# A change to a kernel

A Trainium2 kernel in Tile for eight cores. Each change is traced through the code before it is run; then its result is given, and at the end why.

## The inputs

From the reference program:

~~~python
D_MODEL = 1024
BATCH = 1
SEQ = 256
DEPTH = 1
HEAD_DIM = 64
NSA_HEADS = 8
NSA_KV_GROUPS = 2
NSA_HPG = NSA_HEADS // NSA_KV_GROUPS
NSA_WIDTH = NSA_HEADS * HEAD_DIM
NSA_KV_COLS = NSA_KV_GROUPS * HEAD_DIM
FOX_HEADS = 8
FOX_WIDTH = FOX_HEADS * HEAD_DIM
CMP_BLOCK = 32
CMP_STRIDE = 16
CMP_HIDDEN = 256
SEL_BLOCK = 64
SEL_TOPN = 16
SEL_Q_BLOCK = 32
WINDOW = 512
Q_BLOCK = 128
N_EXPERTS = 32
TOP_K = 4
D_FF = D_MODEL
SWIGLU_LIMIT = 7.0
SWIGLU_ALPHA = 1.702
RMS_EPS = 1e-6
NEG_INF = -1e30
FORCED_SCORE = 1e9
S1 = NSA_WIDTH
S2 = S1 + 6 * NSA_KV_COLS
S3 = S2 + 3 * NSA_HEADS
S4 = S3 + 3 * FOX_WIDTH
S5 = S4 + FOX_HEADS
D_IN = S5 + 2 * D_MODEL
kernel_name = 'hybrid_nsa_fox_moe_block'
~~~

The reference program's inputs, by name, type and shape, before any split over the cores:

~~~text
x: bfloat16 [1, 256, 1024]
g_attn: bfloat16 [1, 1024]
w_in: bfloat16 [1, 1024, 4896]
qn_nsa: bfloat16 [1, 64]
kn_cmp: bfloat16 [1, 64]
kn_sel: bfloat16 [1, 64]
kn_win: bfloat16 [1, 64]
pos_cmp_k: bfloat16 [1, 32, 64]
w_ck1: bfloat16 [1, 2048, 256]
b_ck1: bfloat16 [1, 256]
w_ck2: bfloat16 [1, 256, 64]
b_ck2: bfloat16 [1, 64]
pos_cmp_v: bfloat16 [1, 32, 64]
w_cv1: bfloat16 [1, 2048, 256]
b_cv1: bfloat16 [1, 256]
w_cv2: bfloat16 [1, 256, 64]
b_cv2: bfloat16 [1, 64]
b_nsa_gate: bfloat16 [1, 24]
qn_fox: bfloat16 [1, 64]
kn_fox: bfloat16 [1, 64]
b_forget: bfloat16 [1, 8]
w_up_nsa: bfloat16 [1, 512, 1024]
w_up_fox: bfloat16 [1, 512, 1024]
b_merge: bfloat16 [1, 2048]
w_out: bfloat16 [1, 1024, 1024]
g_mlp: bfloat16 [1, 1024]
w_router: bfloat16 [1, 1024, 32]
b_router: bfloat16 [1, 32]
w_e_gate: bfloat16 [1, 32, 1024, 1024]
b_e_gate: bfloat16 [1, 32, 1024]
w_e_up: bfloat16 [1, 32, 1024, 1024]
b_e_up: bfloat16 [1, 32, 1024]
w_e_down: bfloat16 [1, 32, 1024, 1024]
b_e_down: bfloat16 [1, 32, 1024]
~~~

## The kernel

This version passes the check below.

~~~python
import contextlib
import numpy as np
import ml_dtypes
from concourse import bass, mybir
BF = mybir.dt.bfloat16
F32 = mybir.dt.float32
F16 = mybir.dt.float16
ALU = mybir.AluOpType
ACT = mybir.ActivationFunctionType
AX = mybir.AxisListType
FOUR = ("core_b", "hbm")
ALL8 = ("core_a", "core_b", "hbm")
GROUPS = [list(range(8))]
D, T, H, DH = 1024, 256, 8, 64
NE, LE = 32, 4
CAP = 64
S1, S2, S3, S4, S5 = 512, 1280, 1304, 2840, 2848
NEG = -1e30
NW1 = 8
NW2 = 6
PACE = 4
NCMP = 15
W = [2, 4, 3, 4]
FILL = [6, 5, 2]
KW = [6, 16, 8, 6, 2, 0]
NTAB = 384 + 2 * NCMP
def input_shard_spec():
    e = (None, ALL8, None, None)
    return {
        "w_e_gate": e,
        "w_e_up": e,
        "w_e_down": e,
        "b_e_gate": (None, ALL8, None),
        "b_e_up": (None, ALL8, None),
        "b_e_down": (None, ALL8, None),
        "w_router": (None, ALL8, None),
        "w_ck1": (None, None, FOUR),
        "w_cv1": (None, None, FOUR),
        "b_ck1": (None, FOUR),
        "b_cv1": (None, FOUR),
        "w_ck2": (None, FOUR, None),
        "w_cv2": (None, FOUR, None),
        "w_up_nsa": (None, None, ALL8),
        "w_up_fox": (None, None, ALL8),
        "w_out": (None, None, ALL8),
    }
def _head_rows():
    rows = np.zeros((H, 128, H + 3), np.float32)
    for h in range(H):
        rows[h, :, h] = 1.0
        rows[h, :, H] = 2.0 ** (-(h + 1.0))
        rows[h, :, H + 1] = (h + 1) % 2
        rows[h, :, H + 2] = h % 2
    return rows.astype(ml_dtypes.bfloat16)
def kernel(tc, ins, outs):
    nc = tc.nc
    I = {k: v[0] for k, v in ins.items()}
    out = outs[0][0]
    x, w_in = I["x"], I["w_in"]
    tabs = nc.inline_tensor(_head_rows(), name="head_rows")
    pid_sp = nc.sync.partition_id()
    grp_sp = pid_sp // 4
    st = contextlib.ExitStack()
    with st:
        cst = st.enter_context(tc.sbuf_pool(name="cst", bufs=1))
        ps = st.enter_context(tc.psum_pool(name="ps", bufs=1))
        wpool = st.enter_context(tc.sbuf_pool(name="wexp", bufs=NW1))
        pa_stack = contextlib.ExitStack()
        pap = pa_stack.enter_context(tc.sbuf_pool(name="pa", bufs=1))
        KEEP = {"identb", "uub", "onesb", "sel12", "ball", "xeT", "sel", "selT", "ws", "iota", "rs2", "col", "hot", "xs", "mg", "oT", "yT", "at", "wup", "wo",
                "x1", "h2", "oall", "yall", "aall", "xcT", "gwc", "brf", "plog", "plall", "mhalf", "mone", "call", "cpart"}
        def P(shape, dtype, tag, bufs=4):
            return ps.tile(shape, dtype, name=tag, tag=tag, bufs=bufs)
        def S(shape, dtype, name, tag=None):
            return (cst if name in KEEP else pap).tile(shape, dtype, name=name, tag=tag or name)
        V, A, G, PE = nc.vector, nc.scalar, nc.gpsimd, nc.tensor
        rows = S([19, 128], BF, "rows")
        ball = S([128, D], BF, "ball")
        onesf = S([128, 128], F32, "onesf")
        identf = S([128, 128], F32, "identf")
        mhalf = S([128, 8], F32, "mhalf")
        V.memset(onesf[:], 1.0)
        mone = S([128, 2], F32, "mone")
        V.memset(mone[:], -1.0)
        V.memset(mhalf[:], -0.5)
        V.memset(rows[:], 0.0)
        G.affine_select(identf[:], onesf[:], [[1, 128]], ALU.is_equal, 0.0, base=0, channel_multiplier=-1)
        Q = nc.sync
        def wcols(dst, col, n):
            Q.dma_start(out=dst, in_=w_in[:, bass.ds(col, n)].rearrange("(k p) f -> p k f", p=128))
        def row8(nm):
            return I[nm].rearrange("(k p) -> k p", p=128)
        xs = S([128, 2, D], BF, "xs")
        rowg = S([1, D], BF, "rowg")
        wA = S([128, 8, 320], BF, "wA")
        gcols = S([128, 32], BF, "gcols")
        gall = S([128, 8, 32], BF, "gall")
        wC = S([128, 8, 32], BF, "wC")
        wM = S([128, 8, 256], BF, "wM")
        gb = S([128, 32], BF, "gb")
        hotb = S([128, 11], BF, "hotb")
        pos = S([16, 128], BF, "pos")
        w1 = S([128, 16, 64], BF, "w1")
        w2 = S([128, 64], BF, "w2")
        b2 = S([16, 2, 64], BF, "b2")
        wup = S([128, 8, 128], BF, "wup")
        wo = S([128, 8, 128], BF, "wo")
        wr = S([128, 32], BF, "wr")
        brt = S([128, 32], BF, "brt")
        def load(dst, src):
            Q.dma_start(out=dst, in_=src)
        G.dma_start(out=gb[:, 0:24], in_=I["b_nsa_gate"].unsqueeze(0).broadcast_to([128, 24]))
        G.dma_start(out=gb[:, 24:32], in_=I["b_forget"].unsqueeze(0).broadcast_to([128, 8]))
        small = []
        for i, (nm0, nm1) in enumerate([("qn_nsa", "qn_fox"), ("kn_sel", "kn_fox"), ("kn_win", None), ("kn_cmp", None)]):
            small.append((rows[i : i + 1, 0:64], I[nm0].unsqueeze(0)))
            if nm1:
                small.append((rows[i : i + 1, 64:128], I[nm1].unsqueeze(0)))
        small.append((rows[10:18, :], row8("g_mlp")))
        late = [
            (b2[:, 0, :], I["b_ck2"].unsqueeze(0).broadcast_to([16, 64])),
            (b2[:, 1, :], I["b_cv2"].unsqueeze(0).broadcast_to([16, 64])),
            (wr[:], I["w_router"]),
            (brt[:], I["b_router"].unsqueeze(0).broadcast_to([128, 32])),
        ]
        order_a = contextlib.ExitStack()
        order_b = contextlib.ExitStack()
        order_b.enter_context(tc.manual_schedule(engines={mybir.EngineType.PE}))
        order_a.enter_context(tc.manual_schedule(engines=set(mybir.ALL_ENGINES) - {mybir.EngineType.PE}))
        load(xs[:, 0, :], x[0:128, :])
        load(rowg[:], I["g_attn"].unsqueeze(0))
        first = S([1, 1], F32, "first")
        A.activation(first[:], onesf[0:1, 0:1], ACT.Square)
        A.dma_start(out=xs[:, 1, :], in_=x[128:256, :])
        A.dma_start(out=wo[:], in_=I["w_out"].rearrange("(p k) c -> p k c", k=8))
        A.dma_start(out=wup[64:128], in_=I["w_up_fox"].rearrange("(p k) c -> p k c", k=8))
        wcols(wC[:], pid_sp * 32 + S1, 32)
        load(gcols[:, 0:24], w_in[bass.ds(pid_sp * 128, 128), S2:S3])
        load(gcols[:, 24:32], w_in[bass.ds(pid_sp * 128, 128), S4:S5])
        for dst, src in [
            (0, pid_sp * 64),
            (64, pid_sp * 64 + S3),
            (128, pid_sp * 64 + (S3 + 512)),
            (192, (pid_sp % 4) * 128 + grp_sp * 64 + (S1 + 256)),
            (256, pid_sp * 64 + (S3 + 1024)),
        ]:
            wcols(wA[:, :, dst : dst + 64], src, 64)
            if dst == 64:
                load(hotb[:], tabs[bass.ds(pid_sp, 1)].rearrange("o p f -> (o p) f"))
        def compression(a):
            load(pos[:], I[f"pos_cmp_{a}"].rearrange("(j r) d -> j (r d)", r=2))
            load(w1[:], I[f"w_c{a}1"].rearrange("(j p) m -> p j m", p=128))
            load(rows[4:5, :].rearrange("o (r d) -> o r d", r=2), I[f"b_c{a}1"].unsqueeze(0).unsqueeze(0).broadcast_to([1, 2, 64]))
            for r in range(2):
                load(w2[64 * r : 64 * r + 64], I[f"w_c{a}2"])
        with tc.If(pid_sp < 4) as is_k:
            compression("k")
        with is_k.Else():
            compression("v")
        wcols(wM[:, :, 0:128], pid_sp * 128 + S5, 128)
        load(rows[8:10, :], I["b_merge"].rearrange("(j n p) -> n j p", j=2, p=128)[bass.ds(pid_sp, 1)].rearrange("o j p -> (o j) p"))
        load(rows[18:19, :], row8("g_mlp")[bass.ds(pid_sp, 1)])
        wcols(wM[:, :, 128:256], pid_sp * 128 + (S5 + D), 128)
        load(wup[0:64], I["w_up_nsa"].rearrange("(p k) c -> p k c", k=8))
        stages = [(0, "w_e_gate"), (0, "w_e_up"), (1, "w_e_gate"), (0, "w_e_down"), (1, "w_e_up"), (1, "w_e_down")]
        order = [(pr, nm, c) for pr, nm in stages for c in range(2)]
        recent = []
        wts = {}
        def prefetch(n, pool):
            for pr, nm, c in order[len(wts) // 2 : len(wts) // 2 + n]:
                for q in range(2):
                    wts[2 * pr + q, nm, c] = pool.tile([128, 8, 512], BF, name="wexp", tag="wexp")
                for h in range(2):
                    hs, ds = slice(h * 256, (h + 1) * 256), slice(c * 512 + h * 256, c * 512 + (h + 1) * 256)
                    for kh in range(2):
                        for q in range(2):
                            d = nc.sync.dma_start(
                                out=wts[2 * pr + q, nm, c][:, kh * 4 : kh * 4 + 4, hs],
                                in_=I[nm][2 * pr + q][kh * 512 : (kh + 1) * 512, ds].rearrange("(k p) f -> p k f", p=128),
                            )
                            pace = PACE if len(recent) < 88 else 2 * PACE
                            if len(recent) >= pace:
                                tc.add_manual_dep(
                                    d.ins,
                                    recent[-pace].ins.name,
                                    mybir.DependencyInfo(mybir.DependencyClass.Sync, mybir.DependencyReason.DATA),
                                    reason="pace the prefetch",
                                )
                            recent.append(d)
        prefetch(NW1 // 2, wpool)
        def bcast(dst, src, pattern, view=None):
            with tc.collective(replica_groups=GROUPS, shared_outs=[dst[:]], sems=1) as cc:
                (recv,) = cc.sems
                inc = cc.remote_dma_broadcast_einops(dst[:], src[:] if view is None else view, remote_sem=recv, **pattern)
                cc.wait_inc(recv, inc, acquire=[dst[:]])
        def rsqrt(dst, src, scale, eps):
            np_, n = dst.shape
            V.tensor_scalar(dst, src, scale, eps, ALU.mult, ALU.add)
            G.tensor_tensor(dst, dst, mhalf[0:np_, 0:n], ALU.pow)
        TT = [slice(0, 128), slice(128, 256)]
        Lo, Hi = slice(0, 64), slice(64, 128)
        uu = S([128, 384], F32, "uu")
        iota = S([128, 128], F32, "iota")
        ctab = S([128, 384], BF, "ctab")
        tab = S([128, NTAB], BF, "tab")
        tabf = S([128, NTAB], F32, "tabf")
        slope = S([128, 1], F32, "slope")
        sel12 = S([128, 12, CAP], BF, "sel12")
        score_blocks = [(0, 128, 1, 0), (128, 256, 1, -128), (384, NCMP, 16, 31), (384 + NCMP, NCMP, 16, 31 - 128)]
        def constants_0():
            G.memset(ctab[:], 0.0)
            for lo, n, step, base in score_blocks:
                G.iota(tabf[:, lo : lo + n], [[step, n]], base=base, channel_multiplier=-1, allow_small_or_imprecise_dtypes=True)
            G.affine_select(ctab[:, 0:128], ctab[:, 0:128], [[-1, 128]], ALU.is_ge, NEG, base=0, channel_multiplier=1)
            G.affine_select(ctab[:, 128:384], ctab[:, 128:384], [[-1, 256]], ALU.is_ge, NEG, base=128, channel_multiplier=1)
        def constants_1():
            G.memset(uu[:], 1.0)
            G.affine_select(uu[:], uu[:], [[1, 384]], ALU.is_ge, 0.0, base=-128, channel_multiplier=-1)
            G.iota(iota[:], [[1, 128]], base=0, channel_multiplier=0, allow_small_or_imprecise_dtypes=True)
        def constants_2():
            G.tensor_copy(slope[:], hotb[:, 8:9])
            G.tensor_scalar(tab[:], tabf[:], slope[:], None, ALU.mult)
            for lo, n, step, base in score_blocks:
                G.affine_select(tab[:, lo : lo + n], tab[:, lo : lo + n], [[-step, n]], ALU.is_ge, NEG, base=-base, channel_multiplier=1)
            for dst, src in late[0:2]:
                G.dma_start(out=dst, in_=src)
        def constants_3():
            G.memset(ball[:], 0.0)
            G.memset(sel12[:], 1.0)
            G.affine_select(sel12[:], sel12[:], [[1, 12], [0, CAP]], ALU.is_equal, 0.0, base=0, channel_multiplier=-1)
        pid_v = nc.vector.partition_id()
        identb = S([128, 128], BF, "identb")
        identh = S([128, 128], F16, "identh")
        onesb = S([128, 128], BF, "onesb")
        wide = S([128, 512], BF, "wide")
        V.memset(onesb[:], 1.0)
        V.memset(wide[:], 0.0)
        def warm(pt, n):
            for _ in range(n):
                PE.matmul(pt[:, 0:512], onesb[:], wide[:], start=True, stop=True)
        V.tensor_copy(identh[:], identf[:])
        V.tensor_copy(identb[:], identf[:])
        junk = S([128, D], BF, "junk")
        ss = S([128, 2], F32, "ss")
        rs = S([128, 2], F32, "rs")
        hn = S([128, 2, D], F16, "hn")
        hT = S([128, 8, T], F16, "hT")
        pgn = [P([128, 512], F32, "mm") for _ in range(2)]
        warm(pgn[0], W[0])
        for c in range(2):
            PE.matmul(pgn[c][:], onesb[0:1, :], rowg[:, c * 512 : (c + 1) * 512], start=True, stop=True)
        spare = P([128, 512], F32, "sm")
        warm(spare, W[1])
        for t in range(2):
            A.activation(junk[:], xs[:, t, :], ACT.Square, accum_out=ss[:, t : t + 1])
        constants_0()
        gates_in = contextlib.ExitStack()
        cc_g = gates_in.enter_context(tc.collective(replica_groups=GROUPS, shared_outs=[gall[:]], sems=1))
        for t in range(2):
            rsqrt(rs[:, t : t + 1], ss[:, t : t + 1], 1.0 / D, 1e-6)
            for c in range(2):
                V.scalar_tensor_tensor(hn[:, t, c * 512 : (c + 1) * 512], xs[:, t, c * 512 : (c + 1) * 512], rs[:, t : t + 1], pgn[c][:], ALU.mult, ALU.mult)
            if t == 0:
                constants_1()
            else:
                inc_g = cc_g.remote_dma_broadcast_einops(gall[:], gcols[:], remote_sem=cc_g.sems[0], repeat="R p f -> S p R f")
                cc_g.wait_inc(cc_g.sems[0], inc_g, acquire=[gall[:]])
                gates_in.close()
                for dst, src in small:
                    G.dma_start(out=dst, in_=src)
            ptx = P([128, 8, 128], F16, "mm")
            for k in range(8):
                PE.transpose(ptx[:, k, :], hn[:, t, k * 128 : (k + 1) * 128], identh[:])
            warm(spare, W[2 + t])
            if t == 0:
                A.copy(hT[:, :, TT[t]], ptx[:])
            else:
                A.copy(hT[:, 0:4, TT[t]], ptx[:, 0:4, :])
                V.tensor_copy(hT[:, 4:8, TT[t]], ptx[:, 4:8, :])
        ga = S([128, 2, 4, 8], F32, "ga")
        gbf = S([128, 32], F32, "gbf")
        hot = S([128, 8], F32, "hot")
        pg = P([128, 2, 32], F32, "sm")
        pk = P([128, 2, 128], F32, "mm")
        call = S([16, 8, 128], F32, "call")
        kvall = S([128, 8, 2, 64], F16, "kvall")
        cown = S([32, T], F16, "cown")
        call_c = S([32, 8, T], F16, "call_c")
        cg = S([32, 4, T], F16, "cg")
        shift = S([32, 96], F16, "shift")
        V.memset(shift[:], 0.0)
        V.tensor_copy(shift[:, 32:64], identf[0:32, 0:32])
        shares = contextlib.ExitStack()
        cc_s = shares.enter_context(tc.collective(replica_groups=GROUPS, shared_outs=[call_c[:], kvall[:], call[:]], sems=3))
        def own_columns():
            pown = P([32, T], F32, "mm")
            for k in range(8):
                PE.matmul(pown[:], wC[:, k, :], hT[:, k, :], start=(k == 0), stop=(k == 7))
            A.copy(cown[:], pown[:])
            inc = cc_s.remote_dma_broadcast_einops(call_c[:], cown[:], remote_sem=cc_s.sems[2], repeat="R p f -> S p R f")
            cc_s.wait_inc(cc_s.sems[2], inc, acquire=[call_c[:]])
        def kv_products():
            for j in range(2):
                for r in range(2):
                    for h in range(2):
                        PE.matmul(
                            pk[64 * r : 64 * r + 64, j, :],
                            shift[:, 32 - 32 * h : 96 - 32 * h],
                            cg[:, 2 * j + h].rearrange("p (i r) -> p r i", r=2)[:, r],
                            start=(h == 0),
                            stop=(h == 1),
                        )
        def gate_products(t):
            for k in range(8):
                PE.matmul(pg[:, t, :], hT[:, k, TT[t]], gall[:, k, :], start=(k == 0), stop=(k == 7))
        own_columns()
        constants_2()
        gate_products(0)
        gate_products(1)
        V.tensor_copy(gbf[:], gb[:])
        V.tensor_copy(hot[:], hotb[:, 0:8])
        gz = S([128, 2, 4], F32, "gz")
        for t in range(2):
            V.tensor_tensor(ga[:, t].rearrange("p j h -> p (j h)"), pg[:, t, :], gbf[:], ALU.add)
            V.tensor_tensor(ga[:, t], ga[:, t], hot[:].unsqueeze(1).broadcast_to([128, 4, 8]), ALU.mult)
        V.tensor_reduce(gz[:], ga[:], AX.X, ALU.add)
        lf = S([128, 2], F32, "lf")
        lfa = S([128, 2], F32, "lfa")
        fz = gz[:, :, 3]
        V.tensor_scalar(lfa[:], fz, -1.0, None, ALU.mult)
        V.tensor_tensor(lfa[:], lfa[:], fz, ALU.min)
        V.tensor_scalar(lf[:], fz, 0.0, None, ALU.min)
        gate = S([128, 2, 3], F32, "gate")
        posT = S([128, 16], F32, "posT")
        pq = P([128, 16], BF, "sm")
        PE.transpose(pq[:], pos[:], identb[0:16, 0:16])
        V.tensor_copy(posT[:], pq[:])
        blk = S([128, 2, 16, NCMP], F16, "blk")
        def blocks(r):
            pr = slice(64 * r, 64 * r + 64)
            src = pk[pr].rearrange("p j (c l) -> p j l c", c=16)
            for half in range(2):
                ls = slice(8 * half, 8 * half + 8)
                V.tensor_tensor(
                    blk[pr, :, ls, :],
                    src[:, :, :, half : half + NCMP],
                    posT[pr, ls].unsqueeze(1).unsqueeze(3).broadcast_to([64, 2, 8, NCMP]),
                    ALU.add,
                )
        qT = S([128, T], F32, "qT")
        kT = S([128, T], F32, "kT")
        kwT = S([64, T], F32, "kwT")
        own = S([128, 2, 64], F16, "own")
        kvg = S([128, 4, 2, 64], F16, "kvg")
        V.tensor_copy(cg[:], call_c[:, bass.ds(pid_v // 4 * 4, 4)])
        part_is = S([128, 2], F32, "part_is")
        V.tensor_copy(part_is[:], hotb[:, 9:11])
        vfox = S([128, 2, 64], F16, "vfox")
        qkn = S([128, 2, 3, 64], F32, "qkn")
        sq = S([128, 2, 4, 64], F32, "sq")
        ssh = S([128, 2, 4], F32, "ssh")
        prow = P([128, 20], BF, "sm")
        col = S([128, 19], F32, "col")
        pp = []
        def project(t):
            p_ = P([128, 512], F32, "mm")
            for k in range(8):
                PE.matmul(p_[:, 0:320], hT[:, k, TT[t]], wA[:, k, :], start=(k == 0), stop=(k == 7))
            pp.append(p_)
        def heads(t):
            return pp[t][:, 0:256].rearrange("p (h d) -> p h d", d=64)
        def squares(t):
            A.activation(sq[:, t], heads(t), ACT.Square)
        def scales(t):
            V.tensor_reduce(ssh[:, t], sq[:, t], AX.X, ALU.add)
            rsqrt(ssh[:, t], ssh[:, t], 1.0, 64e-6)
        def norms(t):
            V.tensor_scalar(ssh[:, t, 3:4], ssh[:, t, 3:4], part_is[:, 0:1], part_is[:, 1:2], ALU.mult, ALU.add)
            V.tensor_scalar(own[:, t, :], pp[t][:, 192:256], ssh[:, t, 3:4], None, ALU.mult)
            V.tensor_tensor(qkn[:, t], heads(t)[:, 0:3], ssh[:, t, 0:3].unsqueeze(2).broadcast_to([128, 3, 64]), ALU.mult)
        project(0)
        squares(0)
        A.activation(lfa[:], lfa[:], ACT.Exp)
        A.activation(lfa[:], lfa[:], ACT.Ln, bias=1.0)
        project(1)
        kv_products()
        squares(1)
        A.copy(vfox[:, 0, :], pp[0][:, 256:320])
        A.copy(vfox[:, 1, :], pp[1][:, 256:320])
        scales(0)
        blocks(0)
        blocks(1)
        V.tensor_tensor(lf[:], lf[:], lfa[:], ALU.subtract)
        scales(1)
        pm = P([128, 2, T], F32, "sm")
        def merge(j):
            for k in range(8):
                PE.matmul(pm[:, j, :], wM[:, k, j * 128 : (j + 1) * 128], hT[:, k, :], start=(k == 0), stop=(k == 7))
        merge(0)
        ph = P([128, NCMP], F32, "sm")
        for l in range(16):
            for j in range(2):
                PE.matmul(
                    ph[64 * j : 64 * j + 64],
                    w1[:, l, :],
                    blk[:, j, l],
                    start=(l == 0),
                    stop=(l == 15),
                )
        PE.transpose(prow[:, 0:19], rows[:], identb[0:19, 0:19])
        norms(0)
        V.tensor_copy(col[:], prow[:, 0:19])
        pc = P([1, T], F32, "sm")
        PE.matmul(pc[:], lf[:, 0:1], uu[:, 128:384], start=True, stop=False)
        PE.matmul(pc[:], lf[:, 1:2], uu[:, 0:256], start=False, stop=True)
        w2f = S([128, 128], F32, "w2f")
        G.memset(w2f[:], 0.0)
        b2f = S([16, 128], F32, "b2f")
        uub = S([128, 128], BF, "uub")
        G.tensor_copy(w2f[0:64, 0:64], w2[0:64])
        G.tensor_copy(w2f[64:128, 64:128], w2[64:128])
        z = S([128, NCMP], F32, "z")
        u = S([128, 16], F32, "u")
        V.memset(u[:], 0.0)
        uz = u[:, 0:NCMP]
        V.tensor_scalar(z[:], ph[:], col[:, 4:5], None, ALU.add)
        V.tensor_tensor(uz, z[:], z[:], ALU.mult)
        V.tensor_scalar(uz, uz, 0.044715, 1.0, ALU.mult, ALU.add)
        V.tensor_tensor(uz, uz, z[:], ALU.mult)
        norms(1)
        ncr = S([1, T], F32, "ncr")
        V.tensor_scalar(ncr[:], pc[:], -1.0, None, ALU.mult)
        inc_k = cc_s.remote_dma_broadcast_einops(kvall[:], own[:], remote_sem=cc_s.sems[0], repeat="R p t c -> S p R t c")
        G.tensor_copy(b2f[:], b2[:].rearrange("p j d -> p (j d)"))
        A.activation(uz, uz, ACT.Tanh, scale=0.7978845608028654)
        A.activation(gate[:], gz[:, :, 0:3], ACT.Tanh, scale=0.5)
        V.tensor_scalar(uz, uz, 0.5, 0.5, ALU.mult, ALU.add)
        V.tensor_tensor(uz, uz, z[:], ALU.mult)
        segs = [(slice(0, 128), 0, 1), (slice(128, 384), 1, 2)]
        pkc = P([16, 128], F32, "sm")
        pqk = P([128, 2, T], F32, "mm")
        pkv = P([64, 2, T], F16, "sm")
        sc3 = {}
        sc3[1] = P([128, 512], F32, "mm")
        def bias(br):
            if br != 1:
                sc3[br] = P([128, 512], F32, "mm")
            PE.matmul(sc3[br][:, 0:384], identb[:], (ctab if br == 3 else tab)[:, 0:384], start=True, stop=False)
        def qk_transposes(t):
            for j in range(2):
                PE.transpose(pqk[:, j, TT[t]], qkn[:, t, j : j + 2].rearrange("p h d -> p (h d)"), identf[:])
        qk_transposes(0)
        bias(1)
        bias(3)
        merge(1)
        qk_transposes(1)
        PE.matmul(pkc[:], u[:], w2f[:], start=True, stop=True)
        bias(2)
        kg = S([128, 2], F32, "kg")
        V.tensor_scalar(kg[:], col[:, 1:3], 8.0, None, ALU.mult)
        V.tensor_scalar(qT[:], pqk[:, 0, :], col[:, 0:1], None, ALU.mult)
        A.activation(kT[Hi], pqk[Hi, 1, :], ACT.Copy, scale=kg[Hi, 0:1])
        cpart = S([16, 128], F32, "cpart")
        V.tensor_copy(cpart[:], pkc[:])
        bmf = S([128, 2], F32, "bmf")
        V.tensor_scalar(bmf[:], col[:, 8:10], 0.5, None, ALU.mult)
        kcg = S([64, 1], F32, "kcg")
        V.tensor_scalar(kcg[:], col[0:64, 3:4], 8.0, None, ALU.mult)
        V.tensor_scalar(gate[:], gate[:], 0.5, 0.5, ALU.mult, ALU.add)
        V.tensor_copy(uub[:], uu[:, 127:255])
        G.affine_select(gate[:, 0, 0:1], gate[:, 0, 0:1], [[0, 1]], ALU.is_ge, 0.0, base=-31, channel_multiplier=1)
        inc_c = cc_s.remote_dma_broadcast_einops(call[:], cpart[:], remote_sem=cc_s.sems[1], repeat="R p f -> S p R f")
        cc_s.wait_inc(cc_s.sems[0], inc_k, acquire=[kvall[:]])
        cc_s.wait_inc(cc_s.sems[1], inc_c, acquire=[call[:]])
        shares.close()
        nmx = S([128, 2, 4], F32, "nmx")
        rsum = S([128, 2, 4], F32, "rsum")
        mg = S([128, 2, T], F32, "mg")
        for seg, qt, nk in segs:
            PE.matmul(sc3[3][:, seg], onesf[0:1, :], ncr[:, 0 : 128 * nk], start=False, stop=False)
        qk_of = {1: (qT[Lo], kT[Lo]), 2: (qT[Lo], kwT[Lo]), 3: (qT[Hi], kT[Hi])}
        def scores(*branches):
            for seg, qt, nk in segs:
                for br in branches:
                    qa, ka = qk_of[br]
                    PE.matmul(sc3[br][:, seg], qa[:, qt * 128 : (qt + 1) * 128], ka[:, 0 : 128 * nk], start=False, stop=(qt == 1))
        pb = {br: S([128, 384], F16, f"p{br}") for br in (1, 2, 3)}
        pT = {br: S([128, 3, 128], F16, f"pT{br}") for br in (1, 2, 3)}
        po = P([128, 2, 4, 64], F32, "sm")
        def maxima(br):
            for seg, qt, nk in segs:
                V.tensor_reduce(nmx[:, qt, br : br + 1], sc3[br][:, seg], AX.X, ALU.max, negate=True)
        def exps(br):
            for seg, qt, nk in segs:
                A.activation(pb[br][:, seg], sc3[br][:, seg], ACT.Exp, bias=nmx[:, qt, br : br + 1], accum_out=rsum[:, qt, br : br + 1])
        scores(3)
        V.tensor_copy(kvg[:], kvall[:, bass.ds((pid_v // 4) * 4, 4)])
        for j in range(2):
            for t in range(2):
                PE.transpose(pkv[:, j, TT[t]], kvg[:, 2 * j, t, :], identh[:])
        maxima(3)
        exps(3)
        V.tensor_scalar(kT[Lo], pkv[:, 0, :], kg[Lo, 0:1], None, ALU.mult)
        A.activation(kwT[:], pkv[:, 1, :], ACT.Copy, scale=kg[Lo, 1:2])
        scores(1)
        scores(2)
        kvc = S([16, 128], F32, "kvc")
        vc = S([NCMP, 64], F16, "vc")
        kcn = S([NCMP, 64], F32, "kcn")
        kss = S([NCMP, 1], F32, "kss")
        V.tensor_reduce(
            kvc[:].rearrange("p (a d) -> p a d", a=2),
            call[:, :, bass.ds((pid_v // 4) * 64, 64)].rearrange("p (a r) d -> p a d r", a=2),
            AX.X,
            ALU.add,
        )
        V.tensor_tensor(kvc[:], kvc[:], b2f[:], ALU.add)
        A.activation(kcn[:], kvc[0:NCMP, 0:64], ACT.Square, accum_out=kss[:])
        rsqrt(kss[:], kss[:], 1.0, 64e-6)
        for dst, src in late[2:4]:
            G.dma_start(out=dst, in_=src)
        constants_3()
        for j, nm in enumerate(["b_e_gate", "b_e_up", "b_e_down"]):
            Q.dma_start(out=ball[4 * j : 4 * j + 4, :], in_=I[nm])
        A.copy(vc[:], kvc[0:NCMP, 64:128])
        def p_transposes(br):
            pt = P([128, 3, 128], F16, "mm")
            for j in range(3):
                PE.transpose(pt[:, j, :], pb[br][:, j * 128 : (j + 1) * 128], identh[:])
            V.tensor_copy(pT[br][:], pt[:])
        v_of = {1: kvg[:, 1], 2: kvg[:, 3], 3: vfox[:]}
        def values(br):
            PE.matmul(po[:, 0, br, :], pT[br][:, 0, :], v_of[br][:, 0], start=True, stop=True)
            for kt in range(2):
                PE.matmul(po[:, 1, br, :], pT[br][:, 1 + kt, :], v_of[br][:, kt], start=(kt == 0), stop=(kt == 1))
        pkt = P([64, NCMP], F32, "sm")
        kcT = S([64, NCMP], F32, "kcT")
        sc = P([128, 2, NCMP], F32, "sm")
        pcm = S([128, 2, NCMP], F16, "pcm")
        pct = P([NCMP, 2, 128], F16, "sm")
        pcT = S([NCMP, 2, 128], F16, "pcT")
        poc = P([128, 2, 64], F32, "mm")
        coef = S([128, 2, 4], F32, "coef")
        osc = S([128, 2, 64], F32, "osc")
        on = S([128, 2, 2, 64], F16, "on")
        maxima(1)
        exps(1)
        p_transposes(3)
        values(3)
        maxima(2)
        exps(2)
        V.tensor_scalar(kcn[:], kvc[0:NCMP, 0:64], kss[:], None, ALU.mult)
        PE.transpose(pkt[:], kcn[:], identf[0:NCMP, 0:NCMP])
        V.tensor_scalar(kcT[:], pkt[:], kcg[:], None, ALU.mult)
        p_transposes(1)
        for qt in range(2):
            PE.matmul(sc[:, qt, :], identb[:], tab[:, 384 + NCMP * qt : 384 + NCMP * (qt + 1)], start=True, stop=False)
            PE.matmul(sc[:, qt, :], qT[Lo, TT[qt]], kcT[:], start=False, stop=True)
        values(1)
        V.tensor_reduce(nmx[:, :, 0], sc[:], AX.X, ALU.max, negate=True)
        for qt in range(2):
            A.activation(pcm[:, qt, :], sc[:, qt, :], ACT.Exp, bias=nmx[:, qt, 0:1], accum_out=rsum[:, qt, 0:1])
        p_transposes(2)
        values(2)
        V.reciprocal(coef[:, :, 1:4], rsum[:, :, 1:4])
        V.tensor_tensor(coef[:, :, 1:3], coef[:, :, 1:3], gate[:, :, 1:3], ALU.mult)
        for qt in range(2):
            PE.transpose(pct[:, qt, :], pcm[:, qt, :], identh[:])
        V.tensor_copy(pcT[:], pct[:])
        for qt in range(2):
            PE.matmul(poc[:, qt, :], pcT[:, qt, :], vc[:], start=True, stop=True)
        for t in range(2):
            A.activation(osc[:, t, :], po[:, t, 1, :], ACT.Copy, scale=coef[:, t, 1:2])
        for t in range(2):
            A.activation(on[:, t, 1, :], po[:, t, 3, :], ACT.Copy, scale=coef[:, t, 3:4])
        V.reciprocal(coef[:, :, 0], rsum[:, :, 0])
        V.tensor_tensor(coef[:, :, 0], coef[:, :, 0], gate[:, :, 0], ALU.mult)
        for t in range(2):
            V.scalar_tensor_tensor(osc[:, t, :], po[:, t, 2, :], coef[:, t, 2:3], osc[:, t, :], ALU.mult, ALU.add)
        for t in range(2):
            V.scalar_tensor_tensor(on[:, t, 0, :], poc[:, t, :], coef[:, t, 0:1], osc[:, t, :], ALU.mult, ALU.add)
        pot = P([128, T], F16, "sm")
        for t in range(2):
            PE.transpose(pot[:, TT[t]], on[:, t].rearrange("p b d -> p (b d)"), identh[:])
        oT = S([128, T], F16, "oT")
        V.tensor_copy(oT[:], pot[:])
        for j in range(2):
            A.activation(mg[:, j, :], pm[:, j, :], ACT.Tanh, bias=bmf[:, j : j + 1], scale=0.5)
        xcT = S([128, T], F32, "xcT")
        pxc = P([128, T], BF, "sm")
        xcol = S([128, 2, 128], BF, "xcol")
        V.tensor_copy(xcol[:], xs[:, :, bass.ds(pid_v * 128, 128)])
        for t in range(2):
            PE.transpose(pxc[:, TT[t]], xcol[:, t, :], identb[:])
        V.tensor_copy(xcT[:], pxc[:])
        gwc = S([128, 33], F32, "gwc")
        V.tensor_scalar(gwc[:, 0:32], wr[:], col[:, 18:19], None, ALU.mult)
        V.memset(gwc[:, 32:33], 1.0)
        brf = S([128, 32], F32, "brf")
        V.tensor_copy(brf[:], brt[:])
        order_a.close()
        def keep_warm(n, src):
            idle = P([128, 512], F32, "mm")
            for _ in range(n):
                PE.matmul(idle[:], onesb[:], src, start=True, stop=True)
        keep_warm(KW[0], xs[:, 0, 0:512])
        oall = S([128, 8, T], F16, "oall", "rx0")
        with tc.collective(replica_groups=GROUPS, shared_outs=[oall[:]], sems=1) as cc:
            (recv,) = cc.sems
            inc = 0
            for half in (Lo, Hi):
                view = oT[half].rearrange_multi_partition("(a k) f -> a k f", k=8)
                inc += cc.remote_dma_broadcast_einops(oall[half], view, remote_sem=recv, repeat="R a k f -> S (R a) k f")
            cc.wait_inc(recv, inc, acquire=[oall[:]])
        pa_stack.close()
        w2pool = st.enter_context(tc.sbuf_pool(name="wexp2", bufs=NW2, reuse_waits="tile"))
        prefetch(NW2 // 2, w2pool)
        ex = st.enter_context(tc.sbuf_pool(name="ex", bufs=2, reuse_waits="tile"))
        lt = st.enter_context(tc.sbuf_pool(name="late", bufs=1, reuse_waits="tile"))
        def L(shape, dtype, name, tag=None):
            return lt.tile(shape, dtype, name=name, tag=tag or name)
        pya = P([128, T], F32, "mm")
        pyb = P([128, T], F32, "mm")
        for r in range(8):
            PE.matmul(pya[:], wup[Lo, r, :], oall[Lo, r, :], start=(r == 0), stop=(r == 7))
            PE.matmul(pyb[:], wup[Hi, r, :], oall[Hi, r, :], start=(r == 0), stop=(r == 7))
        keep_warm(KW[1], xs[:, 0, 0:512])
        ya = L([128, T], F32, "ya")
        yb = L([128, T], F32, "yb")
        yT = S([128, T], F16, "yT")
        V.scalar_tensor_tensor(ya[:], mg[:, 0, :], 1.0, pya[:], ALU.add, ALU.mult)
        V.scalar_tensor_tensor(yb[:], mg[:, 1, :], 1.0, pyb[:], ALU.add, ALU.mult)
        V.tensor_tensor(yT[:], ya[:], yb[:], ALU.add)
        yall = S([128, 8, T], F16, "yall", "rx1")
        bcast(yall, yT, dict(repeat="R a k f -> S (R a) k f"), yT[:].rearrange_multi_partition("(a k) f -> a k f", k=8))
        paT = P([128, T], F32, "mm")
        for r in range(8):
            PE.matmul(paT[:], wo[:, r, :], yall[:, r, :], start=(r == 0), stop=(r == 7))
        pat = P([128, 2, 128], F32, "mm")
        for t in range(2):
            for r in range(8):
                PE.matmul(pat[:, t, :], yall[:, r, t * 128 : (t + 1) * 128], wo[:, r, :], start=(r == 0), stop=(r == 7))
        aT = L([128, T], F16, "aT")
        V.tensor_copy(aT[:], paT[:])
        x1cT = L([128, T], F32, "x1cT")
        V.scalar_tensor_tensor(x1cT[:], aT[:], 0.5, xcT[:], ALU.mult, ALU.add)
        sqT = L([128, T], F32, "sqT")
        A.activation(sqT[:], x1cT[:], ACT.Square)
        at = S([128, 2, 128], F16, "at")
        A.copy(at[:], pat[:])
        pl = P([128, 2, 33], F32, "sm")
        for t in range(2):
            tt = slice(t * 128, (t + 1) * 128)
            PE.matmul(pl[:, t, 0:32], x1cT[:, tt], gwc[:, 0:32], start=True, stop=True)
            PE.matmul(pl[:, t, 32:33], sqT[:, tt], gwc[:, 32:33], start=True, stop=True)
        keep_warm(KW[2], xs[:, 0, 0:512])
        plog = S([128, 2, 33], F32, "plog")
        V.tensor_copy(plog[:], pl[:])
        aall = S([128, 2, D], F16, "aall", "rx0")
        plall = S([128, 8, 2, 33], F32, "plall")
        with tc.collective(replica_groups=GROUPS, shared_outs=[aall[:], plall[:]], sems=2) as cc:
            ra, rb = cc.sems
            inc_a = cc.remote_dma_broadcast_einops(aall[:], at[:], remote_sem=ra, repeat="R p t c -> S p t (R c)")
            inc_b = cc.remote_dma_broadcast_einops(plall[:], plog[:], remote_sem=rb, repeat="R p t c -> S p R t c")
            cc.wait_inc(ra, inc_a, acquire=[aall[:]])
            cc.wait_inc(rb, inc_b, acquire=[plall[:]])
        x1b = S([128, 2, D], BF, "h2")
        rs2 = S([128, 2], F32, "rs2")
        lgs = L([128, 2, 33], F32, "lgs")
        lg = L([128, 2, 32], F32, "lg")
        top8 = L([128, 2, 8], F32, "top8")
        nv1 = L([128, 2], F32, "nv1")
        msk = L([128, 2, 4], BF, "msk")
        cw = L([128, 2, 4], F32, "cw")
        e4 = L([128, 2, 4], F32, "e4")
        se = L([128, 2], F32, "se")
        order_c = contextlib.ExitStack()
        order_c.enter_context(tc.manual_schedule(engines={mybir.EngineType.DVE, mybir.EngineType.Activation, mybir.EngineType.Pool}))
        for t in range(2):
            V.scalar_tensor_tensor(x1b[:, t, :], aall[:, t, :], 0.5, xs[:, t, :], ALU.mult, ALU.add)
        for t in range(2):
            keep_warm(KW[3 + t], x1b[:, t, 0:512])
        V.tensor_reduce(lgs[:], plall[:].rearrange("p r t e -> p t e r"), AX.X, ALU.add)
        rsqrt(rs2[:], lgs[:, :, 32], 1.0 / D, 1e-6)
        for t in range(2):
            V.scalar_tensor_tensor(lg[:, t, :], lgs[:, t, 0:32], rs2[:, t : t + 1], brf[:], ALU.mult, ALU.add)
            V.max(top8[:, t, :], lg[:, t, :])
        lgl = lg[:, :, bass.ds(pid_v * LE, LE)]
        V.tensor_tensor(msk[:], lgl, top8[:, :, 3:4].broadcast_to([128, 2, 4]), ALU.is_ge)
        V.tensor_copy(cw[:], lgl)
        pp = P([128, 2, 4], F32, "sm")
        PE.matmul(pp[:, 0, :], uub[:], msk[:, 0, :], start=True, stop=True)
        PE.matmul(pp[:, 1, :], onesb[:], msk[:, 0, :], start=True, stop=False)
        PE.matmul(pp[:, 1, :], uub[:], msk[:, 1, :], start=False, stop=True)
        pn = P([1, 4], F32, "mm")
        for t in range(2):
            PE.matmul(pn[:], onesb[:, 0:1], msk[:, t, :], start=(t == 0), stop=(t == 1))
        PIECES = [(0, 0, 512), (1, 0, 256), (1, 256, 512)]
        accb = [P([128, 512], F32, "sm") for _ in range(4)]
        accs = [[b[:] for b in accb[0:2]]] + [[b[:, t * 256 : t * 256 + 256] for t in range(2)] for b in accb[2:4]]
        for acc in accb:
            PE.matmul(acc[:], ball[32:33, 0:128], ball[32:33, 0:512], start=True, stop=False)
        keep_warm(KW[5], x1b[:, 1, 0:512])
        V.tensor_scalar(nv1[:], top8[:, :, 0], -1.0, None, ALU.mult)
        posm = L([128, 2, 4], F32, "posm")
        V.tensor_scalar(posm[:], msk[:], -4096.0, 4096.0, ALU.mult, ALU.add)
        V.tensor_tensor(posm[:], posm[:], pp[:], ALU.add)
        selr = L([128, 2, 4, CAP], F16, "selr")
        sel = S([128, 2, 4, CAP], BF, "sel")
        for t in range(2):
            V.tensor_tensor(
                sel[:, t],
                iota[:, 0:CAP].unsqueeze(1).broadcast_to([128, 4, CAP]),
                posm[:, t].unsqueeze(2).broadcast_to([128, 4, CAP]),
                ALU.is_equal,
            )
            A.activation(selr[:, t], sel[:, t], ACT.Copy, scale=rs2[:, t : t + 1])
        cnt = L([1, 1], mybir.dt.int32, "cnt")
        V.tensor_reduce(cnt[:], pn[:], AX.X, ALU.max)
        for t in range(2):
            A.activation(cw[:, t, :], cw[:, t, :], ACT.Exp, bias=nv1[:, t : t + 1])
            A.activation(e4[:, t, :], top8[:, t, 0:4], ACT.Exp, bias=nv1[:, t : t + 1], accum_out=se[:, t : t + 1])
        G.tensor_tensor(cw[:], cw[:], msk[:], ALU.mult)
        G.tensor_tensor(se[:], se[:], mone[:], ALU.pow)
        G.tensor_tensor(cw[:], cw[:], se[:].unsqueeze(2).broadcast_to([128, 2, 4]), ALU.mult)
        cwb = L([128, 2, 4, 2], BF, "cwb")
        cwf = L([128, 2, 4], F32, "cwf")
        G.tensor_copy(cwb[:, :, :, 0], cw[:])
        G.tensor_tensor(cwf[:], cw[:], cwb[:, :, :, 0], ALU.subtract)
        G.tensor_copy(cwb[:, :, :, 1], cwf[:])
        order_c.close()
        def gated(pg):
            gc = ex.tile([128, 512], F32, name="gc", bufs=4)
            th = ex.tile([128, 512], F16, name="th", bufs=4)
            V.tensor_scalar(gc[:], pg[:], 7.0, None, ALU.min)
            A.activation(th[:], gc[:], ACT.Tanh, scale=0.851)
            return gc, th
        def merged(gate, pu):
            gc, th = gate
            uc = ex.tile([128, 512], F32, name="uc")
            hd = ex.tile([128, 512], BF, name="hd")
            V.tensor_scalar(uc[:], pu[:], 7.0, -7.0, ALU.min, ALU.max)
            V.scalar_tensor_tensor(uc[:], uc[:], 1.0, gc[:], ALU.add, ALU.mult)
            V.scalar_tensor_tensor(hd[:], th[:], 1.0, uc[:], ALU.add, ALU.mult)
            return hd
        def combine_part(i, lhs, ye, last):
            c, lo, hi = PIECES[i]
            for t in range(2):
                PE.matmul(accs[i][t], lhs[:, t, :], ye[:, lo:hi], start=False, stop=last and (i == 0 or t == 1))
        def more_slots(e, pos, cw):
            sb = L([128, 2, 128], BF, "sb", "x1cT")
            selr2 = L([128, 2, 128], F16, "selr2")
            for t in range(2):
                V.tensor_scalar(selr2[:, t, :], iota[:], pos[:, t, 0:1], rs2[:, t : t + 1], ALU.is_equal, ALU.mult)
                V.tensor_scalar(sb[:, t], iota[:], pos[:, t, 0:1], None, ALU.is_equal)
            bias = L([3, D], BF, "bias")
            for j, nm in enumerate(["gate", "up", "down"]):
                G.dma_start(out=bias[j : j + 1, :], in_=I["b_e_" + nm][bass.ds(e, 1)])
            xo = L([128, 8, 128], BF, "xo")
            for kk in range(2):
                pt = P([128, 4, 128], F32, "mm")
                for q in range(4):
                    k = 4 * kk + q
                    for t in range(2):
                        PE.matmul(pt[:, q], x1b[:, t, k * 128 : (k + 1) * 128], selr2[:, t, :], start=(t == 0), stop=(t == 1))
                    A.activation(xo[:, k], pt[:, q], ACT.Copy, scale=col[:, 10 + k : 11 + k])
            pw = P([128, 2], F32, "mm")
            pt = P([128, 2, 128], BF, "mm")
            for t in range(2):
                PE.matmul(pw[:], sb[:, t], cw[:, t, 0, :], start=(t == 0), stop=(t == 1))
                PE.transpose(pt[:, t, :], sb[:, t], identb[:])
            wso = L([128, 1], F32, "wso")
            sTo = L([128, 2, 128], BF, "sTo", "sqT")
            V.tensor_reduce(wso[:], pw[:], AX.X, ALU.add)
            V.tensor_copy(sTo[:], pt[:])
            def rows_of(j, c, lhs):
                pt = P([128, 512], F32, "mm")
                PE.matmul(pt[:], identb[0:3, j : j + 1].broadcast_to([3, 128]), bias[:, c * 512 : (c + 1) * 512], start=True, stop=False)
                for h in range(2):
                    wt = L([128, 4, 512], BF, "wt")
                    src = I["w_e_" + "gate up down".split()[j]][bass.ds(e, 1), h * 512 : (h + 1) * 512, c * 512 : (c + 1) * 512]
                    G.dma_start(out=wt[:], in_=src.rearrange("o (k p) f -> p (o k) f", p=128))
                    for k in range(4):
                        PE.matmul(pt[:], lhs[:, 4 * h + k, :], wt[:, k, :], start=False, stop=(h == 1 and k == 3))
                return pt
            ho = ex.tile([128, 8, 128], BF, name="hdT")
            for c in range(2):
                hd = merged(gated(rows_of(0, c, xo)), rows_of(1, c, xo))
                pt = P([128, 4, 128], BF, "mm")
                for j in range(4):
                    PE.transpose(pt[:, j, :], hd[:, j * 128 : (j + 1) * 128], identb[:])
                A.activation(ho[:, 4 * c : 4 * c + 4, :], pt[:], ACT.Copy, scale=0.5)
            for c in range(2):
                py = rows_of(2, c, ho)
                ye = ex.tile([128, 512], BF, name="ye")
                A.activation(ye[:], py[:], ACT.Copy, scale=wso[:])
                for i in [(0,), (1, 2)][c]:
                    combine_part(i, sTo, ye, False)
            tp, tw = L([128, 2, 4], F32, "tp"), L([128, 2, 4, 2], BF, "tw")
            V.tensor_copy(tp[:], pos[:])
            V.tensor_copy(pos[:, :, 0:3], tp[:, :, 1:4])
            V.tensor_scalar(pos[:, :, 3:4], tp[:, :, 0:1], -128.0, None, ALU.add)
            V.tensor_copy(tw[:], cw[:])
            V.tensor_copy(cw[:, :, 0:3], tw[:, :, 1:4])
            V.tensor_copy(cw[:, :, 3:4], tw[:, :, 0:1])
        n_max = nc.values_load(cnt[0:1, 0:1], min_val=0, max_val=T)
        with tc.If(n_max > CAP):
            V.tensor_scalar(posm[:], posm[:], -float(CAP), None, ALU.add)
            with tc.For_i(0, (n_max + (127 - CAP)) // 128 * LE, 1) as i:
                more_slots(i % LE, posm, cwb)
        xeT = S([128, 8, 4, CAP], BF, "xeT")
        for kk in range(4):
            pt = P([128, 2, 4, CAP], F32, "mm")
            for q in range(2):
                k = 2 * kk + q
                for t in range(2):
                    PE.matmul(pt[:, q], x1b[:, t, k * 128 : (k + 1) * 128], selr[:, t], start=(t == 0), stop=(t == 1))
            for q in range(2):
                k = 2 * kk + q
                if q == 0:
                    V.tensor_scalar(xeT[:, k], pt[:, q], col[:, 10 + k : 11 + k], None, ALU.mult)
                else:
                    A.activation(xeT[:, k], pt[:, q], ACT.Copy, scale=col[:, 10 + k : 11 + k])
        x1o = []
        for i, (c, lo, hi) in enumerate(PIECES):
            n = (hi - lo) // 8
            own = bass.ds(pid_v * n + (c * 512 + lo), n)
            x1o.append(L([128, 2, n], F32, f"x1o{i}"))
            V.scalar_tensor_tensor(x1o[i][:], aall[:, :, own], 0.5, xs[:, :, own], ALU.mult, ALU.add)
        def product(pt, pr, nm, row, lhs, c, lo, hi, ks=range(8)):
            for q in range(2 if ks[0] == 0 else 0):
                PE.matmul(pt[64 * q : 64 * q + 64, lo:hi], sel12[:, row + 2 * pr + q, :], ball[:, c * 512 + lo : c * 512 + hi], start=True, stop=False)
            for k in ks:
                for q in range(2):
                    PE.matmul(pt[64 * q : 64 * q + 64, lo:hi], lhs(k, q), wts[2 * pr + q, nm, c][:, k, lo:hi], start=False, stop=(k == 7))
        gcs, hds, hdTs = {}, {}, {}
        def gate_half(pr, c):
            pg = P([128, 512], F32, "mm")
            product(pg, pr, "w_e_gate", 0, lambda k, q: xeT[:, k, 2 * pr + q, :], c, 0, 512)
            gcs[pr, c] = gated(pg)
        def up_half(pr, c):
            pu = P([128, 512], F32, "mm")
            product(pu, pr, "w_e_up", 4, lambda k, q: xeT[:, k, 2 * pr + q, :], c, 0, 512)
            hds[pr, c] = merged(gcs[pr, c], pu)
        def hidden_transposes(pr, c):
            if c == 0:
                hdTs[pr] = ex.tile([128, 8, 128], BF, name="hdT")
            pt = P([128, 4, 128], BF, "mm")
            for j in range(4):
                PE.transpose(pt[:, j, :], hds[pr, c][:, j * 128 : (j + 1) * 128], identb[:])
            A.activation(hdTs[pr][:, 4 * c : 4 * c + 4, :], pt[:], ACT.Copy, scale=0.5)
        yes, pys = {}, {}
        def down_part(pr, c, lo, hi, ks=range(8)):
            if ks[0] == 0 and (lo == 0 or len(ks) < 8):
                pys[pr, c] = P([128, 512], F32, "mm")
                yes[pr, c] = ex.tile([128, 512], BF, name="ye")
            py, ye = pys[pr, c], yes[pr, c]
            product(py, pr, "w_e_down", 8, lambda k, q: hdTs[pr][:, k, 64 * q : 64 * q + 64], c, lo, hi, ks)
            if ks[-1] == 7:
                A.activation(ye[:, lo:hi], py[:, lo:hi], ACT.Copy, scale=ws[:, pr : pr + 1])
        def down_half(pr, c):
            down_part(pr, c, 0, 512)
        def combine_half(pr, c):
            for i in [(0,), (1, 2)][c]:
                combine_part(i, selT[:, pr], yes[pr, c], False)
        def halves(f, pr):
            for c in range(2):
                f(pr, c)
        halves(gate_half, 0)
        ws = S([128, 2], F32, "ws")
        selT = S([128, 2, 2, 128], BF, "selT")
        ptb = P([128, 2, 2, 128], BF, "mm")
        pws = P([128, 2, 2, 2], F32, "mm")
        for pr in range(2):
            pw = pws[:, pr]
            for t in range(2):
                pair = sel[:, t, 2 * pr : 2 * pr + 2, :].rearrange("p e s -> p (e s)")
                PE.matmul(pw.rearrange("p e h -> p (e h)"), pair, cwb[:, t, 2 * pr : 2 * pr + 2, :].rearrange("p e h -> p (e h)"), start=(t == 0), stop=(t == 1))
                PE.transpose(ptb[:, pr, t, :], pair, identb[:])
            for q in range(2):
                hs = slice(64 * q, 64 * q + 64)
                V.tensor_reduce(ws[hs, pr : pr + 1], pw[hs, q, :], AX.X, ALU.add)
        A.copy(selT[:], ptb[:])
        prefetch(len(order), wpool)
        halves(up_half, 0)
        halves(gate_half, 1)
        halves(hidden_transposes, 0)
        halves(down_half, 0)
        up_half(1, 0)
        halves(combine_half, 0)
        up_half(1, 1)
        widths = [hi - lo for c, lo, hi in PIECES]
        part = [L([128, 2, n], BF, f"part{i}") for i, n in enumerate(widths)]
        got = [L([128, 8, 2, n // 8], BF, f"got{i}") for i, n in enumerate(widths)]
        fin = [L([128, 2, n // 8], BF, f"fin{i}") for i, n in enumerate(widths)]
        res = [L([128, 2, n], BF, f"res{i}") for i, n in enumerate(widths)]
        spare = P([128, 512], F32, "mm")
        def warm_up(n):
            for _ in range(n):
                PE.matmul(spare[:], onesb[:], sel12[:, 0:8].rearrange("p r s -> p (r s)"), start=True, stop=True)
        with tc.collective(replica_groups=GROUPS, shared_outs=[g[:] for g in got + res], sems=6) as cc:
            sm, inc, last = cc.sems, {}, []
            def scatter(i):
                combine_part(i, selT[:, 1], yes[1, PIECES[i][0]], True)
                if i == 0:
                    V.tensor_copy(part[i][:, 0, :], accs[i][0])
                    A.copy(part[i][:, 1, :], accs[i][1])
                else:
                    A.copy(part[i][:], accb[1 + i][:].rearrange("p (t c) -> p t c", t=2))
                inc[i] = cc.remote_dma_broadcast_einops(got[i][:], part[i][:], remote_sem=sm[i], rearrange="R p t (S c) -> S p R t c")
            def gather(i):
                cc.wait_inc(sm[i], inc[i], acquire=[got[i][:]])
                pf = P([128, 2, widths[i] // 8], F32, "mm")
                for r in range(8):
                    mm = PE.matmul(pf[:], identb[:], got[i][:, r], start=(r == 0), stop=(r == 7))
                V.tensor_tensor(fin[i][:], pf[:], x1o[i][:], ALU.add)
                last.append(mm)
            def spread(i):
                inc[3 + i] = cc.remote_dma_broadcast_einops(res[i][:], fin[i][:], remote_sem=sm[3 + i], repeat="R p t c -> S p t (R c)")
            hidden_transposes(1, 0)
            warm_up(FILL[0])
            hidden_transposes(1, 1)
            down_part(1, 0, 0, 256)
            warm_up(FILL[1])
            down_part(1, 0, 256, 512)
            warm_up(FILL[2])
            scatter(0)
            down_part(1, 1, 0, 256)
            ye_1 = yes[1, 1]
            scatter(1)
            down_part(1, 1, 256, 512, range(0, 4))
            yes[1, 1], ye_2 = ye_1, yes[1, 1]
            yes[1, 1] = ye_2
            down_part(1, 1, 256, 512, range(4, 8))
            gather(0)
            spread(0)
            scatter(2)
            gather(1)
            spread(1)
            gather(2)
            spread(2)
            order_b.close()
            for i, (c, lo, hi) in enumerate(PIECES):
                cc.wait_inc(sm[3 + i], inc[3 + i], acquire=[res[i][:]])
                d = nc.sync.dma_start(out=out[:, c * 512 + lo : c * 512 + hi].rearrange("(t p) f -> p t f", p=128), in_=res[i][:])
                if i < 2:
                    tc.add_manual_dep(
                        d.ins,
                        last[2].ins.name,
                        mybir.DependencyInfo(mybir.DependencyClass.Sync, mybir.DependencyReason.DATA),
                        reason="exchanges of the last piece first",
                    )
~~~

## The check

Each version is built for the chip and then run in the instruction-level simulator with its race detector on. The run must end, and the outputs must be finite and agree with the reference within bounds. A version can fail by a data race, a semaphore race, a deadlock, NaN or inf, wrong values, a read of memory that it has not written, or a refusal by the build. The simulator fills memory that was never written with NaN and refuses most reads of bytes that still belong to an earlier tile. Tile gives a tile its slot at its first write; tiles of one tag take their slots in the order in which the code first writes them, while other ready work may be reordered; a deadlock over slots is found when the kernel is built. The race detector takes semaphore waits and drains, with what follows from them, as order. Queue order serves between TensorE's matmuls and transposes, except in the row-tile case below; on another engine it does not order a compute instruction's write after an earlier compute instruction's read, whatever the distance. It also counts as data races, when nothing orders them, two engines on one PSUM bank and 32-partition quadrant, reads included; two matmuls from different row tiles of one tiling mode into one bank and quadrant; and two Pool instructions in which different Q7 cores both read or both write the same 16 partitions, the cores being counted from each operand's start partition. A wait on an engine's compute instruction covers its earlier compute instructions. Most reads of SBUF or PSUM bytes last written under another tensor's name are refused, padding included.

## Change 1, to the kernel above

~~~diff
--- before.py
+++ after.py
@@ -20,8 +20,8 @@
 NW2 = 6
 PACE = 4
 NCMP = 15
-W = [2, 4, 3, 4]
-FILL = [6, 5, 2]
+W = [2, 2, 1, 3]
+FILL = [6, 0, 0]
 KW = [6, 16, 8, 6, 2, 0]
 NTAB = 384 + 2 * NCMP
 def input_shard_spec():
@@ -256,10 +256,15 @@
         constants_0()
         gates_in = contextlib.ExitStack()
         cc_g = gates_in.enter_context(tc.collective(replica_groups=GROUPS, shared_outs=[gall[:]], sems=1))
-        for t in range(2):
-            rsqrt(rs[:, t : t + 1], ss[:, t : t + 1], 1.0 / D, 1e-6)
-            for c in range(2):
-                V.scalar_tensor_tensor(hn[:, t, c * 512 : (c + 1) * 512], xs[:, t, c * 512 : (c + 1) * 512], rs[:, t : t + 1], pgn[c][:], ALU.mult, ALU.mult)
+        def normed(t, c):
+            cs = slice(c * 512, (c + 1) * 512)
+            V.scalar_tensor_tensor(hn[:, t, cs], xs[:, t, cs], rs[:, t : t + 1], pgn[c][:], ALU.mult, ALU.mult)
+        rsqrt(rs[:, 0:1], ss[:, 0:1], 1.0 / D, 1e-6)
+        for t in range(2):
+            normed(t, 0)
+            if t == 0:
+                rsqrt(rs[:, 1:2], ss[:, 1:2], 1.0 / D, 1e-6)
+            normed(t, 1)
             if t == 0:
                 constants_1()
             else:
@@ -352,7 +357,6 @@
         kwT = S([64, T], F32, "kwT")
         own = S([128, 2, 64], F16, "own")
         kvg = S([128, 4, 2, 64], F16, "kvg")
-        V.tensor_copy(cg[:], call_c[:, bass.ds(pid_v // 4 * 4, 4)])
         part_is = S([128, 2], F32, "part_is")
         V.tensor_copy(part_is[:], hotb[:, 9:11])
         vfox = S([128, 2, 64], F16, "vfox")
@@ -383,15 +387,16 @@
         A.activation(lfa[:], lfa[:], ACT.Exp)
         A.activation(lfa[:], lfa[:], ACT.Ln, bias=1.0)
         project(1)
-        kv_products()
         squares(1)
         A.copy(vfox[:, 0, :], pp[0][:, 256:320])
         A.copy(vfox[:, 1, :], pp[1][:, 256:320])
         scales(0)
+        V.tensor_copy(cg[:], call_c[:, bass.ds(pid_v // 4 * 4, 4)])
+        kv_products()
         blocks(0)
-        blocks(1)
         V.tensor_tensor(lf[:], lf[:], lfa[:], ALU.subtract)
         scales(1)
+        blocks(1)
         pm = P([128, 2, T], F32, "sm")
         def merge(j):
             for k in range(8):
~~~

### Trace

1. Hunks in the diff's order.
 - `W = [2, 2, 1, 3]`, `FILL = [6, 0, 0]`: counts of dummy matmuls into `pgn[0]`, the first `spare` (tag "sm"), and the late `spare` (tag "mm").
 - `normed(t, c)` replaces the inner loop. `rsqrt` for column 0 is hoisted, and the one for column 1 sits between `normed(0, 0)` and `normed(0, 1)`. It touches `rs`, `ss`, `hn`, `xs` and `pgn`.
 - The copy into `cg` leaves its place before `part_is`.
 - `kv_products()` moves after `scales(0)`, with the `cg` copy directly before it. `blocks(1)` moves after `scales(1)`. These touch `cg`, `call_c`, `pk` (tag "mm"), `blk`, `lf`, `ssh` and `sq`.

2. Counts in `W`. `warm(pgn[0], 2)` writes bank columns 0 to 511 with `start=True`. Then `PE.matmul(pgn[c][:], onesb[0:1, :], rowg..., start=True, stop=True)` overwrites all of it. Could a dummy sum remain in `pgn[0]`? The Trainium skill states that a first matmul clears the written-bits of the bank and overwrites, and TensorE matmuls complete in program order, so the value is the `rowg` broadcast for any W[0]. For the first `spare`, `warm` runs 2, then 1, then 3 times. It is still first written at W[1]=2, and nothing reads it. The "sm" order stays `spare`, `pg`, `pq`, `pm`, and so on.

3. Counts in `FILL`. `warm_up(0)` runs `for _ in range(0)` and emits nothing. Is the late `spare` left without a write? `warm_up(FILL[0])` still gives 6 matmuls, after `hidden_transposes(1, 0)`, so its place in the "mm" sequence is unchanged: pt of (1,0), `spare`, pt of (1,1), `pys[1,0]`. Its last access now comes before `down_part(1, 0, 0, 256)` and not after it. Its slot frees earlier, which can only remove waits. Did the removed matmuls carry an order that something relied on? They read the constants `onesb` and `sel12` and write a bank that nothing reads. `scatter(0)` depends on `yes[1, 0]`, written by ScalarE's copy, and on `accs`; those edges come from the tiles themselves.

4. The norm loop, by hand.
 - V: tensor_scalar on `rs[:, 0:1]`. G: pow on `rs[:, 0:1]`.
 - t=0: V `normed(0, 0)` reads `rs[:, 0:1]`, `pgn[0]` and xs[:, 0, 0:512]. V then scales ss[:, 1:2] into `rs[:, 1:2]`, and G applies pow. V `normed(0, 1)` uses `rs[:, 0:1]` and `pgn[1]`. G runs `constants_1()`. PE transposes the 8 pieces of hn[:, 0].
 - t=1: `normed(1, 0)` and `normed(1, 1)` read `rs[:, 1:2]`, after the G pow. The else branch then sends `gcols` into `gall`.

 Is `ss[:, 1:2]` written before its read? Both ScalarE Squares with `accum_out=ss[:, t : t + 1]` are issued in the earlier loop, before `constants_0()`, and they read only `xs`. The edge from ScalarE to V is a traced dependency. `manual_schedule` fixes the order of issue, and Tile still generates the semaphores.

5. Does the new order race on `rs`? V reads column 0 in `normed(0, 1)` while G writes column 1; each column is 4 bytes per partition, and the two do not overlap. In column 1, G's in-place pow follows V's tensor_scalar, and `normed(1, 0)` follows the pow, all through traced tiles. On Pool the order becomes pow 0, pow 1, `constants_1`. Each of these operands starts at partition 0, so each Q7 core stays on its own 16 partitions. `constants_1` writes `uu` and `iota`, which neither pow touches. The operands of `normed` are those of the removed inner call: one PSUM tensor input and SBUF inputs all starting at partition 0.

6. The `cg` copy. Who writes `call_c` before the read? `own_columns()` sends `cown`, and `cc_s.wait_inc(cc_s.sems[2], inc, acquire=[call_c[:]])` stands before `constants_2()`, far above the new place. `shares.close()` comes much later, so the copy is still inside the collective. Is `cg` written before its readers? The copy is now the line above `kv_products()`, whose rhs is `cg[:, 2 * j + h]`; no reader lies between the old and the new place. `pid_v` is read long before.

7. Deadlock through V. The copy now follows V's part of `scales(0)`, which waits for `sq[:, 0]` from ScalarE, which waits for `project(0)` on PE. PE's order is `project(0)`, `project(1)`, `kv_products`, exactly as before, since no PE instruction lies between the old and new places. So V waits on PE work that precedes the PE work waiting on `cg`. Could a peer wait for this core's copy? The broadcast of `call_c` needs `pown` and `cown` on each core, which come earlier, and nothing from this copy. ScalarE runs `squares(0)`, Exp, Ln, `squares(1)` and the `vfox` copies, and none of them reads `cg`, `pk` or `blk`. That leaves no cycle.

8. "mm" slots, four banks. First-write order: `pgn[0]`, `pgn[1]`, ptx (t=0), ptx (t=1), `pown`, pp[0], pp[1], `pk`, `pqk`, `sc3[1]`, `sc3[3]`, `sc3[2]`. The order is unchanged, as `pk` still comes after `project(1)`. When `pk` is written, `pp[0]` and `pp[1]` are live. `pgn` is free after `normed(1, 1)`, ptx after the `hT` copies, and `pown` after the `cown` copy. `pqk` takes the bank of `pown` or another free one. `sc3[1]`, `sc3[3]` and `sc3[2]` then need `pp[0]`, `pp[1]` and `pk` released: `norms(0)`, `norms(1)`, `vfox` and `blocks(1)`. Does V reach `blocks(1)` and `norms(1)` without those biases? On V the order is `cg`, `blocks(0)`, lf subtract, `scales(1)`, `blocks(1)`, `norms(0)`, `col`, z, `norms(1)`. They need `kv_products`, `prow` and `ph`, all earlier on PE than `bias(1)`. The releases come.

9. `blocks` split apart. `blocks(0)` reads partitions 0 to 63 of `pk` and `blocks(1)` partitions 64 to 127, all after the 8 matmuls. Between them run lf subtract and `scales(1)`, which do not touch `pk` or `blk`. `ph` reads `blk[:, j, l]` over all 128 partitions and comes after `blocks(1)` in the code. PE's next writes, `merge(0)` into `pm`, go to another bank, so no engine meets V on `pk`'s bank. `lf` is read by the `pc` matmuls, still after the subtract, and `lfa`'s Ln is earlier on ScalarE. `scales(1)` needs `sq[:, 1]` from `squares(1)`, printed before.

10. Weighing. The moves keep every writer before its reader, PE's order of tiles is untouched, and the filler counts alter only time. The riskiest new access is `kv_products` reading the late-copied `cg`; the `V.tensor_copy(cg[:], ...)` line directly above it closes that, with `wait_inc` on `sems[2]` earlier. The forecast is a pass.

Verdict before the run: it passes the check (chance of passing: 93 in 100).

### Result

The version passed the check.

## Why change 1 passed

A near version read memory that it had not written, or went out of bounds:

~~~text
concourse.bass_interp.WorkerFailure: Worker process crashed during simulation: 1 (exit code 1), 2 (exit code 1), 3 (exit code 1), 4 (exit code 1), 5 (exit code 1), 6 (exit code 1), 7 (exit code 1), 8 (exit code 1)
Worker 1 raised RuntimeError: Attempt to read data for sbuf tensor cg_315 (id: 61) accessed memory that's uninitialized
(The other workers' errors are in this exception's `raised`, and on stderr.)
~~~

From that version to this one:

~~~diff
--- before.py
+++ after.py
@@ -388,5 +388,4 @@
         A.activation(lfa[:], lfa[:], ACT.Ln, bias=1.0)
         project(1)
-        kv_products()
         squares(1)
         A.copy(vfox[:, 0, :], pp[0][:, 256:320])
@@ -394,4 +393,5 @@
         scales(0)
         V.tensor_copy(cg[:], call_c[:, bass.ds(pid_v // 4 * 4, 4)])
+        kv_products()
         blocks(0)
         V.tensor_tensor(lf[:], lf[:], lfa[:], ALU.subtract)
~~~

The delicate place is the moved copy into `cg`. `kv_products()` reads `cg[:, 2 * j + h]` as its moving operand, and the only writer of `cg` is `V.tensor_copy(cg[:], call_c[:, bass.ds(pid_v // 4 * 4, 4)])`. Tile traces dependencies in the order the code writes instructions, so a read written before its only write has nothing to wait for. In this version the copy stands directly above `kv_products()`, so the matmuls wait for it.

The near version differs only in where that call stands: after `project(1)`, with the copy still below `scales(0)`. There the matmuls read `cg` before any write, and the message says so: sbuf tensor `cg_315` "accessed memory that's uninitialized". That is worker 1's error; all eight workers crashed, and the errors of the others are not printed. Moving the one line `kv_products()` below the copy removes this.

The copy's own source holds too. `cc_s.wait_inc(cc_s.sems[2], inc, acquire=[call_c[:]])` in `own_columns()` is written earlier. It holds no engine itself; it makes later reads of `call_c` on this core wait for the count, and the moved copy is such a later read. The other moves keep writers first: the tensor_scalar and pow on `rs[:, 1:2]` precede `normed(1, 0)`, and both `blocks` calls precede the `ph` matmuls.

On a chip. No chip run of this version is shown, and a pass in the simulator leaves that open.

The trace in hindsight. The forecast was right, and step 6 decided it: it names the copy above `kv_products()` and the earlier acquire of `call_c`. The near version's failure is exactly the case that step tested.

Step 7 is right where it says "exactly as before, since no PE instruction lies between the old and new places": between the two places of the `kv_products()` call stand only ScalarE, V and Pool instructions, so `project(1)` and `kv_products()` are still adjacent on PE.

Step 8 assigns banks without printing the allocator's choices; its first-write order recounts correctly as twelve tiles. The result settles its doubt about slots for this build.

To carry over. When a producer copy is moved later under Tile, check that every reader's call, including one hidden in a helper such as `kv_products()`, is still written after it; a read written before its only write gets no dependency and meets unwritten memory.
